# A change to a kernel

A Trainium2 kernel in Tile. Each change is traced through the code before it is run; then its result is given, and at the end why.

## The inputs

From the reference program:

~~~python
D_MODEL = 1024
BATCH = 1
SEQ = 512
DEPTH = 1
POOL_WINDOWS = (2, 4, 8, 16)
POOL_GROUPS = len(POOL_WINDOWS)
POOL_GROUP_W = 128
POOL_W = POOL_GROUPS * POOL_GROUP_W
N_HEADS = 8
HEAD_DIM = 64
N_KV_GROUPS = 2
HEADS_PER_GROUP = N_HEADS // N_KV_GROUPS
ATTN_W = N_HEADS * HEAD_DIM
KV_W = N_KV_GROUPS * HEAD_DIM
N_KV_SLOTS = 6
N_NSA_BRANCHES = 3
CMP_BLOCK = 32
CMP_STRIDE = 16
CMP_HIDDEN = 128
SEL_BLOCK = 64
N_SELECT = 16
WINDOW = 512
QUERY_CHUNK = 16
ROPE_THETA = 500000.0
ROT_DIM = HEAD_DIM // 4
N_MERGE = 2
D_FF = 2816
CONV_WIDTH = 3
IN_W = POOL_W + ATTN_W + N_KV_SLOTS * KV_W + N_HEADS * N_NSA_BRANCHES + N_MERGE * D_MODEL
RMS_EPS = 1e-6
NEG_INF = -1e30
SEL_FORCE = 1e9
kernel_name = "hybrid_pool_nsa_convffn"
_drawn_inputs = setup_inputs
def setup_inputs(seed: int = 0) -> dict:
    key = jax.random.key(seed)
    ks = jax.random.split(key, 20)
    f32 = jnp.float32
    def nrm(k, shape, s):
        return jax.random.normal(k, shape, f32) * s
    x = jax.random.normal(ks[0], (BATCH, SEQ, D_MODEL), f32)
    offsets = jax.random.randint(ks[1], (BATCH, 1), 0, 4096, dtype=jnp.int32)
    positions = (jnp.arange(SEQ, dtype=jnp.int32)[None, :] + offsets).astype(jnp.int32)
    return {
        "x": x,
        "positions": positions,
        "mix_norm_g": 1.0 + nrm(ks[2], (DEPTH, D_MODEL), 0.05),
        "w_in": nrm(ks[3], (DEPTH, D_MODEL, IN_W), D_MODEL ** -0.5),
        "q_norm_g": 1.0 + nrm(ks[4], (DEPTH, HEAD_DIM), 0.05),
        "k_norm_g": 1.0 + nrm(ks[5], (DEPTH, 3, HEAD_DIM), 0.05),
        "cmp_pe": nrm(ks[6], (DEPTH, 2, CMP_BLOCK, HEAD_DIM), 0.1),
        "cmp_w1": nrm(ks[7], (DEPTH, 2, CMP_BLOCK, HEAD_DIM, CMP_HIDDEN), (CMP_BLOCK * HEAD_DIM) ** -0.5),
        "cmp_w2": nrm(ks[8], (DEPTH, 2, CMP_HIDDEN, HEAD_DIM), CMP_HIDDEN ** -0.5),
        "pool_w": nrm(ks[9], (DEPTH, POOL_GROUPS, POOL_GROUP_W, POOL_GROUP_W), POOL_GROUP_W ** -0.5),
        "pool_scale": 1.0 + nrm(ks[10], (DEPTH, POOL_W), 0.1),
        "w_pool_out": nrm(ks[11], (DEPTH, POOL_W, D_MODEL), POOL_W ** -0.5),
        "w_nsa_out": nrm(ks[12], (DEPTH, ATTN_W, D_MODEL), ATTN_W ** -0.5),
        "w_out": nrm(ks[13], (DEPTH, D_MODEL, D_MODEL), D_MODEL ** -0.5),
        "ffn_norm_g": 1.0 + nrm(ks[14], (DEPTH, D_MODEL), 0.05),
        "w_up": nrm(ks[15], (DEPTH, D_MODEL, 2 * D_FF), D_MODEL ** -0.5),
        "conv_w": nrm(ks[16], (DEPTH, CONV_WIDTH, D_FF), CONV_WIDTH ** -0.5),
        "conv_b": nrm(ks[17], (DEPTH, D_FF), 0.01),
        "w_down": nrm(ks[18], (DEPTH, D_FF, D_MODEL), D_FF ** -0.5),
    }
def setup_inputs(seed=0):
    import zlib
    import numpy as np
    out = dict(_drawn_inputs(seed))
    spreads = {}
    factors = {'q_norm_g': 8.0, 'k_norm_g': 8.0, 'cmp_pe': 4.043, 'conv_b': 8.0}
    for name, (base, spread) in spreads.items():
        noise = np.random.default_rng([zlib.crc32(name.encode()), seed]).standard_normal(out[name].shape)
        drawn = base * np.exp(spread * noise) if base else spread * noise
        out[name] = jnp.asarray(drawn.astype(out[name].dtype))
    for name, factor in factors.items():
        out[name] = (out[name] * factor).astype(out[name].dtype)
    return out
~~~

## The kernel

This version passes the check below. Parts that the changes do not touch are left out, as marked.

~~~python
import math
from contextlib import ExitStack, contextmanager
import concourse.bass as bass
import concourse.tile as tile
from concourse import mybir
from concourse._compat import with_exitstack
F32 = mybir.dt.float32
F32R = mybir.dt.float32r
I32 = mybir.dt.int32
AF = mybir.ActivationFunctionType
ALU = mybir.AluOpType
AX = mybir.AxisListType.X
P = 128
T = 512
NT = 4
D = 1024
KD = 8
H = 8
DH = 64
NB = 31
FF = 2816
KF = 22
# ... lines 23 to 33 left out
for _n, _w in (("mixg", 8), ("ffng", 8), ("pscale", 4), ("convw", 66), ("convb", 22),
# ... lines 35 to 40 left out
for _n, _w in (("ident", 128), ("cmask", 128), ("valid", 4), ("recip", 64), ("inv", 8), ("mask", 512)):
    CST[_n] = (_o, _o + _w)
    _o += _w
NCST = CST["mask"][0]
# ... lines 45 to 50 stand in the diff
FILL = {f: (0, 0, 0, 0) for f in range(22)}
FILL.update({f: (0, 1, 0, 0) for f in range(3, 22)})
FILL[3] = (0, 4, 0, 0)
FILL.update({f: (0, 1, 1, 0) for f in range(8, 17)})
FILL.update({20: (0, 0, 0, 0), 21: (0, 0, 0, 0)})
# ... lines 56 to 61 left out
LANDS = (1.0, 1.0, 1.5, 1.5, 2.0, 2.0)
# ... lines 63 to 65 left out
def _span(x):
    ap = [list(v) for v in x.ap]
# ... lines 68 to 76 left out
def _cols(x):
    n = 1
    for _, c in list(x.ap)[1:]:
        n *= c
    return n
class Op:
    __slots__ = ("i", "eng", "calls", "cost", "tail", "land", "deps", "succ", "allocs", "tiles", "stream", "left",
                 "ready", "start", "fin", "due", "hand", "port")
    def __init__(self, i, eng, stream):
        self.i, self.eng, self.stream = i, eng, stream
        self.calls, self.cost, self.tail, self.land = [], 0.0, 0.0, 0
        self.deps, self.succ, self.allocs, self.tiles = set(), [], [], set()
        self.due, self.port = 0.0, False
class Engine:
    def __init__(self, plan, name):
        self.plan, self.name = plan, name
    def __getattr__(self, method):
        def call(*a, **kw):
            self.plan.note(self.name, method, a, kw)
        return call
class Plan:
    OUT = ("out", "accum_out", "ap")
    FIFO = ("wraw", "whi", "wlo")
    def __init__(self, nc, found):
        self.found, self.made, self.slot = found, [], {}
        self.real = {"PE": nc.tensor, "ACT": nc.scalar, "DVE": nc.vector, "POOL": nc.gpsimd, "SP": nc.sync}
        self.engines = [Engine(self, n) for n in ("PE", "ACT", "DVE", "POOL", "SP")]
        self.ops, self.tag, self.writes, self.reads, self.users = [], {}, {}, {}, {}
        self.caps, self.rank, self.count, self.psum, self.early = {}, {}, {}, set(), {}
        self.fine = set()
        self.stream, self.open, self.after = "m", None, []
        self.span, self.lead, self.base = [0, 0], LEAD, BASE
    def tile(self, pool, shape, dt, name, tag, bufs, psum=False):
        if self.found:
            if tag not in self.caps:
                for i in range(bufs):
                    pool.tile(self.found[2][tag, i], dt, name=tag, tag="%s.%d" % (tag, i), bufs=1)
            at = self.found[1][len(self.made)]
            t = pool.tile(list(shape), dt, name=name, tag="%s.%d" % (tag, at), bufs=1)
        else:
            t = pool.tile(list(shape), dt, name=name, tag=tag, bufs=bufs)
        n = t.tensor.name
        self.made.append((n, list(shape)))
        self.tag[n] = tag
        self.caps[tag] = bufs
        self.users[n] = []
        self.rank[n] = self.count.get(tag, 0)
        self.count[tag] = self.rank[n] + 1
        if psum:
            self.psum.add(n)
        return t
# ... lines 128 to 133 left out
    def unit(self):
        self.open = "new"
        yield
        self.open = None
    @contextmanager
    def behind(self, *ops):
        old, self.after = self.after, list(ops)
        yield
        self.after = old
    def last(self):
        return self.ops[-1]
    def note(self, eng, method, a, kw):
# ... lines 146 to 158 left out
        ins = [v for v in a[1:] if hasattr(v, "tensor")]
        ins += [v for k, v in kw.items() if k not in self.OUT and hasattr(v, "tensor")]
        op.calls.append((method, a, kw))
        cost, tail, land = self.price(eng, method, outs, ins, a, kw)
        op.cost += cost
        op.port |= eng == "POOL" and method[:6] == "tensor" or eng == "DVE" and not any(
            x.tensor.name in self.psum for x in ins)
        op.tail = tail
        op.land = max(op.land, land)
        if kw.get("accum_op") is not None:
            ins.append(outs[0])
        for x, w in [(x, False) for x in ins] + [(x, True) for x in outs]:
            n = x.tensor.name
            if n not in self.tag:
                continue
            r = (0, 999, 0, 1 << 30) if n in self.psum and n not in self.fine else _span(x)
            past = list(self.writes.get(n, ()))
            if w:
                past += self.reads.get(n, ())
            for o, q in past:
                if o is not op and r[0] < q[1] and q[0] < r[1] and r[2] < q[3] and q[2] < r[3]:
                    op.deps.add(o.i)
            (self.writes if w else self.reads).setdefault(n, []).append((op, r))
            if not self.users[n]:
                op.allocs.append(n)
            if op not in self.users[n][-1:]:
                self.users[n].append(op)
    def price(self, eng, method, outs, ins, a, kw):
        n = max(_cols(x) for x in outs + ins)
        if method == "dma_start":
            x = outs[0]
            size = x.ap[0][1] * _cols(x) * 4 if hasattr(x, "ap") else 0
            return (0.87 if eng == "POOL" else 0.45), 0.0, size * (1.75 if kw.get("accum_op") is not None else 1.0)
        if eng == "PE":
# ... lines 193 to 214 stand in the diff
    def run(self, key, reserve, land, rate=RATE, extra=EXTRA, fixed=None):
        ops = self.ops
        ahead = 0 if fixed else AHEAD
        engs = ("PE", "ACT", "DVE", "POOL", "SP")
        free = {t: [(0.0, "", i) for i in range(c)] for t, c in self.caps.items()}
        slot = self.slot if fixed else {}
        nxt = {t: 0 for t in self.FIFO}
        left = {n: len(u) for n, u in self.users.items()}
        clock = dict.fromkeys(engs, 0.0)
        port, now, line = [0.0, ""], [0.0], [0]
        queue = {e: [] for e in engs}
        count = dict.fromkeys(engs, 0)
        pool = {e: [] for e in engs}
        heads = {}
        for o in ops:
            o.left, o.ready, o.start, o.hand = len(o.deps), 0.0, None, []
            if o.eng == "PE":
                heads.setdefault(o.stream, []).append(o)
            elif not o.left:
                pool[o.eng].append(o)
        at = dict.fromkeys(heads, 0)
        done = {"m": 0.0, "f": 0.0}
        total = {s: sum(o.cost for o in l if s == "f" or self.span[0] <= o.i <= self.span[1]) for s, l in heads.items()}
        order = []
        def finish(o):
            for n in o.tiles:
                left[n] -= 1
                if not left[n]:
# ... lines 243 to 249 stand in the diff
            while True:
                act = [l for l in queue.values() if l and l[0][0] <= now[0]]
                t = min((l[0][0] for l in queue.values() if l and l[0][0] > now[0]), default=1e18)
                head = None
                if act:
                    l = min(act, key=lambda l: l[0][1])
# ... lines 256 to 262 left out
                if head:
                    o = head.pop(0)[2]
                    o.fin = t + land + (extra if o.eng == "POOL" else 0.0)
                    finish(o)
                    return True
        def when(o):
            t, seen = o.ready, {}
            for n in o.allocs:
                g = self.tag[n]
                seen[g] = k = seen.get(g, 0) + 1
                f = free[g]
                if fixed:
                    past = [x[0] for x in f if x[1:] == slot[n]]
                    if not past:
                        return None
                    t = max(t, past[0])
                    continue
                if g in nxt and self.rank[n] != nxt[g] or n in self.early and self.early[n] != line[0]:
                    return None
                if len(f) < k + (0 if g != "pg" else ahead if n in self.early else reserve if o.stream == "f" else 0):
                    return None
                t = max(t, min(f)[0] if k == 1 else sorted(f)[k - 1][0])
            return max(t, clock[o.eng], port[0] if o.port and o.eng != port[1] else 0.0)
        def pick(e):
            if fixed:
# ... lines 288 to 308 left out
        while len(order) < len(ops):
# ... lines 310 to 316 left out
            if best is None:
                raise RuntimeError("no order found: %d of %d" % (len(order), len(ops)))
            w, o = best
            o.start = w
            clock[o.eng] = w + o.cost
            if o.port:
                port[:] = [w + o.cost, o.eng]
            o.fin = w + o.cost + o.tail
            if o.land:
                queue[o.eng].append([w + o.cost + 0.7, o.land / rate, o])
            count[o.eng] += 1
            if o.eng == "PE":
                at[o.stream] += 1
                if o.stream == "f" or self.span[0] <= o.i <= self.span[1]:
                    done[o.stream] += o.cost / total[o.stream]
            else:
                pool[o.eng].remove(o)
            for n in o.allocs:
                g = self.tag[n]
                f = free[g]
                past = [x for x in f if x[1:] == slot[n]][0] if fixed else min(f)
                slot[n] = past[1:]
                f.remove(past)
                for u in self.users.get(past[1], ()):
                    u.hand.append(o)
                if g in nxt:
                    nxt[g] += 1
                if n in self.early:
                    line[0] += 1
            order.append(o)
            if not o.land:
                finish(o)
        settle(1e17)
        while settle(1e17):
            pass
        self.slot = slot
        return order, max(clock.values())
    def dues(self, order):
        lost, end, due = 0.0, 0.0, {}
        for o in order:
            if o.eng == "PE":
                lost += max(0.0, o.start - end)
                end = o.start + o.cost
                due[o.i] = o.start - lost + self.base
        for o in reversed(order):
            d = due.get(o.i, 1e9)
            for s in o.succ + o.hand:
                d = min(d, s.due - 0.06 - (o.fin - o.start))
            o.due = d
    def search(self, tries, reserve):
        for n, u in self.users.items():
            for o in u:
                o.tiles.add(n)
        for o in self.ops:
            for d in o.deps:
                self.ops[d].succ.append(o)
        key = [float(o.i) for o in self.ops]
        best = None
        for i in range(tries):
            order, _ = self.run(key, reserve, LANDS[i % len(LANDS)])
            self.dues(order)
            key = [o.due for o in self.ops]
            fixed = {e: [o for o in order if o.eng == e] for e in ("PE", "ACT", "DVE", "POOL", "SP")}
            spans = sum(self.run(key, 0, *trial, fixed)[1] for trial in TRIALS)
            if best is None or spans < best[0]:
                best = (spans, [o.i for o in order], self.slot)
        size, at = {}, {n: x[1] for n, x in best[2].items()}
# ... lines 384 to 397 left out
def hybrid_layer(ctx: ExitStack, tc: tile.TileContext, found, first, xT, pos, par, cst, poolw, w1, wa, wb, wf,
                 wpo, wno, wout, wup, wdn, wdz, out):
    nc = tc.nc
    pl = Plan(nc, found)
    PE, ACT, DVE, POOL, SP = pl.engines
    sb = ctx.enter_context(tc.tile_pool(name="sb", bufs=1))
    ps = ctx.enter_context(tc.tile_pool(name="ps", bufs=1, space=bass.MemoryType.PSUM, reuse_waits="tile"))
    dr = ctx.enter_context(tc.tile_pool(name="dr", bufs=1, space=bass.MemoryType.DRAM))
# ... lines 406 to 408 left out
    def page(name, shape=(P, T), dt=F32):
        return pl.tile(sb, shape, dt, name, "pg", PAGES)
    def soon(name, dt=F32):
        t = page(name, dt=dt)
        pl.early[t.tensor.name] = len(pl.early)
        return t
    def keep(name, shape, dt=F32, bufs=1):
        return pl.tile(sb, shape, dt, name, "t_" + name, bufs)
    def bank(tag, shape=(P, T)):
        return pl.tile(ps, shape, F32, tag, tag, {"mm": 2, "tr": 3, "av": 1, "sc": 1}[tag], psum=True)
    def split(dst_hi, dst_lo, src, scale=None):
        if scale is None:
            ACT.activation(dst_hi, src, AF.Copy)
            DVE.tensor_sub(dst_lo, src, f32(dst_hi))
        else:
            ACT.activation(dst_hi, src, AF.Copy, scale=scale)
            DVE.scalar_tensor_tensor(dst_lo, src, scale, f32(dst_hi), op0=ALU.mult, op1=ALU.subtract)
    def split_by_dma(hi, lo, x):
        ACT.activation(lo, x, AF.Copy, scale=-1.0)
        POOL.dma_start(lo, x, accum_op=ALU.add)
        ACT.activation(hi, x, AF.Copy)
    def ring(name, dt=F32):
        return pl.tile(sb, (P, 1024), dt, name, name, RINGS[name])
    def weights(ap, width, lo="d"):
        raw, hi, low = ring("wraw"), ring("whi", F32R), ring("wlo", F32R)
        SP.dma_start(raw[:, :width], ap)
        if lo == "d":
            ACT.activation(low[:, :width], raw[:, :width], AF.Copy, scale=-1.0)
            POOL.dma_start(low[:, :width], raw[:, :width], accum_op=ALU.add)
            ACT.activation(hi[:, :width], raw[:, :width], AF.Copy)
        else:
            if lo == "w":
                DVE.tensor_copy(hi[:, :width], raw[:, :width])
            else:
                ACT.activation(hi[:, :width], raw[:, :width], AF.Copy)
            DVE.tensor_sub(low[:, :width], raw[:, :width], f32(hi[:, :width]))
# ... lines 445 to 450 stand in the diff
            c = slice((k - koff) * P, (k - koff + 1) * P)
            with pl.unit():
                PE.matmul(pt, wh[:, c], xh[k], start=(k == first), stop=False)
                PE.matmul(pt, wh[:, c], xl[k], start=False, stop=False)
                PE.matmul(pt, wl[:, c], xh[k], start=False, stop=(k == nk - 1))
    def rsqrt(dst, v, tmp):
        y, a = dst, tmp
        DVE.tensor_copy(a, v.bitcast(I32))
        DVE.tensor_scalar(y.bitcast(I32), a, -0.5, 1597463007.0, op0=ALU.mult, op1=ALU.add)
        for _ in range(3):
            DVE.scalar_tensor_tensor(a, y, -0.5, y, op0=ALU.mult, op1=ALU.mult)
            DVE.tensor_mul(a, a, v)
            DVE.scalar_tensor_tensor(y, a, 1.5, y, op0=ALU.add, op1=ALU.mult)
# ... lines 464 to 471 left out
    def R(n):
        return pr[:, PAR[n][0]:PAR[n][1]]
    ident = C("ident")
    cmask = keep("mask", (P, T))
    mask = cmask.rearrange("p (a b) -> p a b", a=NT)
# ... lines 477 to 482 left out
    mixg = x0[:, 0:8]
# ... lines 484 to 488 left out
    pt = bank("mm")
    for i in range(8):
        PE.matmul(pt[:, 0:P], ones, ones, start=(i == 0), stop=(i == 7))
    xr, xh, xl = [None] * KD, [None] * KD, [None] * KD
# ... lines 493 to 500 left out
    def round_a(k):
        wh, wl = wak[k]
# ... lines 503 to 516 left out
    rb = keep("rb", (P, T))
    def norm_rstd(acc_tile, dst, tag):
        pt = bank(tag)
# ... lines 520 to 529 left out
        pt = bank(tag)
# ... lines 531 to 539 left out
        xh[k], xl[k] = page("xh", dt=F32R), page("xl", dt=F32R)
# ... lines 541 to 607 left out
    vv, gates = [None] * NT, keep("gates", (P, NT, 24))
    bw = []
    for c, (k0, k1) in enumerate(((0, 3), (3, 6), (6, 8))):
# ... lines 611 to 617 left out
    for t in range(NT):
        pt = bank("mm")
        tk = slice(t * P, (t + 1) * P)
        for k in range(KD):
            wh, wl = bw[k]
# ... lines 623 to 633 left out
        vv[t] = v
    b_done = pl.last()
    vg = keep("vg", (P, 2, 2, NT, 2))
    DVE.tensor_scalar(gates, gates, 1.0, 0.5, op0=ALU.add, op1=ALU.mult)
# ... lines 638 to 661 left out
    pl.span = [pl.last().i, 0]
    QT, KT = {}, {}
# ... lines 664 to 667 left out
    def qk_transpose(t):
        pt, pk = bank("tr", (P, 4, P)), bank("tr", (P, 2, P))
# ... lines 670 to 678 left out
        for g in range(2):
# ... lines 680 to 682 left out
            k0, k1 = (KT[s, a, g][:, j] for s in range(2))
# ... lines 684 to 695 left out
    def feature(i, hi, lo):
        wh, wl = weights(flat(wf[i]), 1024)
        pt = bank("mm")
# ... lines 699 to 701 left out
    gpy, thn = [None] * 8, [None] * 8
    tdr = [pl.tile(dr, (P, T), F32, "tdr", "tdr", 8) for _ in range(8)]
    gdr = [pl.tile(dr, (P, T), F32, "gdr", "gdr", 8) for _ in range(8)]
# ... lines 705 to 707 left out
    with pl.on("f"):
# ... lines 709 to 738 left out
        def gate(lst, f, base):
            pt = feature(base + f, xh, xl)
            lst[f] = page("th")
            DVE.tensor_mul(lst[f], pt, rb)
            ACT.activation(lst[f], lst[f], AF.Tanh, scale=0.5)
            if lst is thn:
                SP.dma_start(tdr[f], thn[f])
        def mix(gi):
            hi, lo = pooled[gi]
            pt = bank("mm")
            with pl.unit():
                PE.matmul(pt, pwh[:, gi], hi, start=True, stop=False)
                PE.matmul(pt, pwh[:, gi], lo, start=False, stop=False)
                PE.matmul(pt, pwl[:, gi], hi, start=False, stop=True)
            yh_, yl_ = page("yph", dt=F32R), page("ypl", dt=F32R)
            split(yh_, yl_, pt, pscale[:, gi:gi + 1])
            yph.append(yh_)
            ypl.append(yl_)
        def pool_out(c):
            wh, wl = weights(wpo[c].rearrange("p a k n -> p (a k n)"), 1024)
            for f in (2 * c, 2 * c + 1):
                o = (f % 2) * 512
                pt = bank("mm")
# ... lines 762 to 773 stand in the diff
            SP.dma_start(pw, poolw)
        split(pwh, pwl, pw)
        pool_in(0)
        gate(thn, 7, 14)
        pool_in(1)
        mix(0)
        gate(gpy, 0, 6)
        pool_in(2)
        mix(1)
        gate(gpy, 1, 6)
        pool_in(3)
        mix(2)
        gate(gpy, 2, 6)
# ... lines 787 to 799 left out
    for i in range(2):
# ... lines 801 to 809 left out
        pt = bank("tr")
# ... lines 811 to 818 left out
        pt = bank("tr")
# ... lines 820 to 824 left out
        th = keep("hth", (P, 2, NB), bufs=2)
# ... lines 826 to 845 left out
    ks = keep("kcsp", (64, 2, 2, DH), F32R)
# ... lines 847 to 849 left out
    vst = keep("vst", (P, 2, 2, P), F32R)
# ... lines 851 to 862 left out
        pt = bank("tr")
# ... lines 864 to 869 left out
    PTc = {g: pl.tile(sb, (P, 2, T), F32R, "ptc", "ptc", 1) for g in range(2)}
# ... lines 871 to 874 left out
        pt = bank("tr", (P, NT, 2, 2, 32))
# ... lines 876 to 891 left out
        ACT.activation(e, e, AF.Exp, scale=-1.0)
# ... lines 893 to 910 left out
    def scores(h, i):
        g, hh = divmod(h, 4)
        n = i + 1
        pt = bank("sc", (P, 4, 2, P)) if n > 2 else bank("tr", (P, 2, 2, P))
# ... lines 915 to 929 left out
        for b in range(2):
            ACT.activation(pp[b], pp[b], AF.Exp, bias=sm[:, 0, b:b + 1], scale=-1.0,
                           accum_out=sm[:, 1, b:b + 1])
# ... lines 933 to 952 left out
        for (b, r), pt in zip(parts, pts):
            hi, lo = PZ[b] if r == 2 else (pl.tile(sb, (P, T), F32R, "pt", "pt", 6) for _ in range(2))
# ... lines 955 to 979 left out
    def av_out(h):
# ... lines 981 to 986 left out
        ACT.activation(tmp[0:64], o[64:128], AF.Copy)
        DVE.tensor_add(x[c * 64:(c + 1) * 64], o[0:64], tmp[0:64])
        if c == 1:
            split(Oh[h // 2], Ol[h // 2], x)
# ... lines 991 to 996 left out
    cmp_softmax(0)
    scores(0, 3)
    extra = {(0, 1): lambda: cmp_transpose(0)}
# ... lines 1000 to 1005 stand in the diff
                scores(h + 1, i)
        steps = (lambda: nxt(3), lambda: transposes(h, (0, 0), (0, 1), (0, 2)), lambda: nxt(2), lambda: None,
                 lambda: nxt(1), lambda: transposes(h, (1, 0), (1, 1), (1, 2)),
                 lambda: av(h, 0), lambda: nxt(0), lambda: av(h, 1), lambda: av_out(h))
        for si, step in enumerate(steps):
# ... lines 1011 to 1016 stand in the diff
    def any_bank():
        turn[0] += 1
        return bank(("mm", "tr", "tr", "mm", "tr", "av")[turn[0] % 6])
    H2 = T // 2
    LO, HI = slice(0, H2), slice(H2, T)
    def sums_of(b1, b2):
        ta, tb = page("ta"), page("tb")
        DVE.tensor_sub(ta[:, :H2], b1[:, :H2], b1[:, H2:])
        DVE.scalar_tensor_tensor(ta[:, H2:], ta[:, :H2], -1.0, b2[:, H2:], op0=ALU.mult, op1=ALU.subtract)
        DVE.tensor_sub(tb[:, :H2], b2[:, H2:], b1[:, H2:])
        DVE.scalar_tensor_tensor(tb[:, H2:], ta[:, H2:], -1.0, b2[:, :H2], op0=ALU.mult, op1=ALU.subtract)
        return ta, tb
# ... lines 1029 to 1038 stand in the diff
                    PE.matmul(back(bank_[:, :H2]), w[:, c], back(x(k)), start=k0 and k == 0 and j == 0,
                              stop=k == nk - 1 and j == 2, skip_group_check=True)
    def raws(w, row, first, second, when):
        r1, r2 = soon("r1")[:, :w], soon("r2")[:, :w]
        with pl.behind(*when):
# ... lines 1044 to 1070 stand in the diff
            lo, hi = soon("sl", F32R)[:, :w], soon("sh", F32R)[:, :w]
            split_by_dma(hi, lo, x)
            return hi, lo
        if pre:
            a11, a12 = pair(), pair()
            split(*a11, rl)
            split(*a12, rh)
        else:
            a1 = ring("whi", F32R)[:, :2 * w], ring("wlo", F32R)[:, :2 * w]
            split(*a1, rg)
            a11, a12 = (tuple(q[:, i * w:(i + 1) * w] for q in a1) for i in range(2))
        s3 = soon("s3")[:, :w]
        DVE.tensor_add(s3, rl, r1)
        h5 = summed(r2)
        DVE.tensor_add(r1, r1, r2)
        h3 = summed(s3)
        DVE.tensor_add(rl, rl, r1)
        h1 = summed(r1)
        h2 = pair()
        split(*h2, rl)
# ... lines 1091 to 1110 stand in the diff
            done(0, LO)
            product(by, h3, mv(3, 0), False, nk)
            add(o1, HI, by, -1)
            done(1, HI)
            product(bq, h4, mv(1, 1), False, nk)
            add(o0, HI, bq, 1)
            done(0, HI)
            def end():
                product(by, h5, mv(3, 1), False, nk)
                add(o1, LO, by, -1)
# ... lines 1121 to 1146 stand in the diff
    def take(f):
        gh[f], gl[f] = page("gh", dt=F32R), page("gl", dt=F32R)
        split(gh[f], gl[f], x2[f], ffng[:, f:f + 1])
        if f:
            sq = page("sq")
            ACT.activation(sq, x2[f], AF.Square)
# ... lines 1153 to 1173 stand in the diff
    nh, nl, th, tl = {}, {}, {}, {}
    yh, yl = [None] * KF, [None] * KF
    tt, t2 = ([x[:, 0], x[:, 1], y] for x, y in
              ((pl.tile(sb, (P, 2, T), F32R, "th", n, 1), pl.tile(sb, (P, T), F32R, "th", "t_" + m, 1))
               for n, m in (("ptc", "vst"), ("t_cst", "mask"))))
    tt.append(page("th", dt=F32R))
    t3 = [pl.tile(sb, (P, T), F32R, n, "t_" + n, 1) for n in ("oraw", "ot")]
    b11 = [[pl.tile(sb, (P, T), F32R, "nh", "pt", 6) for _ in range(2)] for _ in range(2)]
    def halves(k):
        u = [page("xb"), page("xb")]
        for x, j in zip(u, (k, k + 4)):
            DVE.scalar_tensor_tensor(x, x2[j], ffng[:, j:j + 1], rb, op0=ALU.mult, op1=ALU.mult)
        c = slice((k % 2) * H2, (k % 2 + 1) * H2)
# ... lines 1187 to 1197 left out
        ACT.activation(t, pg, AF.Identity, scale=convw[:, f, 2:3], bias=convb[:, f:f + 1])
# ... lines 1199 to 1204 left out
    def split_y(f, y):
# ... lines 1206 to 1213 left out
        if f > LAST:
            k = (f - LAST) // 2
            for i, x in enumerate(sums_of(ylast[f - 1], y)):
                zh[k, i], zl[k, i] = page("zh", dt=F32R), page("zl", dt=F32R)
                split(zh[k, i], zl[k, i], x)
    def movy(i, half):
        c = slice(half * H2, (half + 1) * H2)
        if i < 2:
            return tuple((lambda k, q=q: q[LAST + 2 * k + i][:, c]) for q in (yh, yl))
        return tuple((lambda k, q=q: q[k, i - 2][:, c]) for q in (zh, zl))
    def up_plain(f):
        pts = []
        for s in range(2):
            wh, wl = weights(flat(wup[f, s]), 1024, "v" if f in DIRECT else "d")
            pt = any_bank()
# ... lines 1229 to 1235 stand in the diff
            if f == 0 and s == 0:
                norm_rstd(acc, rstd2, "tr")
        pg, pv = pts
        y, g = page("y"), page("fg")
        DVE.tensor_mul(g, pg, rb)
        t = conv(f, g, g)
        DVE.tensor_mul(y, pv, rb)
        DVE.tensor_mul(y, y, t)
        split_y(f, y)
    def mov(i, half):
        if i == 0:
            return (lambda k: nh[k]), (lambda k: nl[k])
        if i == 1:
            return tuple((lambda k, q=q: q[k + 4][:, half * H2:(half + 1) * H2]) for q in (nh, nl))
        return tuple((lambda k, q=q: q[k, i - 2][:, half * H2:(half + 1) * H2]) for q in (th, tl))
    held, fills = [], []
# ... lines 1252 to 1255 left out
        for _ in range(n):
            if fills:
                fills.pop(0)(free)
    def dn_group(g):
# ... lines 1260 to 1264 left out
        def part(pt, c, a, k0, k1):
            wh, wl = box[c]
            s = slice(a * n * P, (a + 1) * n * P)
            mm3(pt, wh[:, s], wl[:, s], yh, yl, a0 + k0, a0 + k1, koff=a0, nk=a1, first=a0)
        def one(c, a, free):
            if a == 0:
                load(c)
            pt = any_bank() if free else bank("sc", (P, 2, T))[:, 0]
            part(pt, c, a, 0, n)
            DVE.tensor_add(x2[2 * c + a], pt, x2[2 * c + a])
        def both(free):
            load(0)
            pts = any_bank(), any_bank()
            for k0, k1 in ((0, n - 1), (n - 1, n)):
                for a in range(2):
                    part(pts[a], 0, a, k0, k1)
            for a in range(2):
                DVE.tensor_add(x2[a], pts[a], x2[a])
        if g == 0:
            fills.extend((both, lambda free: None))
        for c in range(g == 0, 4):
# ... lines 1286 to 1292 stand in the diff
        g, y = page("fg"), page("y")
        product(bx, a11, mov(0, 0), True)
        begun.append(pl.last())
        ACT.activation(by[:, :H2], bx[:, :H2], AF.Copy)
        more = list(held)
        del held[:]
        if more:
            more[0]()
        fill(n1, f == PLAIN)
        product(by, h2, mov(2, 1), False)
        ACT.activation(u2, by[:, :H2], AF.Copy)
        if more:
            more[1]()
# ... lines 1306 to 1313 left out
        def end1():
            product(by, h5, mov(3, 1), False)
            DVE.tensor_copy(y[:, :H2], by[:, :H2])
        def end2():
            product(bq, h4, mov(1, 1), False)
            DVE.tensor_add(g[:, H2:], bq[:, :H2], u2)
            t = conv(f, g, g)
            DVE.scalar_tensor_tensor(y, y, -1.0, t, op0=ALU.mult, op1=ALU.mult)
            split_y(f, y)
        held.extend((end1, end2))
    for f in range(KF):
# ... lines 1325 to 1327 left out
        if f < PLAIN:
# ... lines 1329 to 1337 left out
    def put(f, c):
        if f > 5:
            SP.dma_start(out[f, :, c], x2[f][:, c])
        elif c == (LO if f % 2 else HI):
# ... lines 1342 to 1348 stand in the diff
        return pl.search(TRIES, RESERVE)
    pl.emit()
_INS = ["first", "xT", "pos", "par", "cst", "poolw", "w1", "wa", "wb", "wf", "wpo", "wno", "wout", "wup", "wdn", "wdz"]
def _layout(x, positions, mix_norm_g, w_in, q_norm_g, k_norm_g, cmp_pe, cmp_w1, cmp_w2, pool_w,
# ... lines 1353 to 1357 left out
    A["xT"] = x.T.reshape(KD, P, T)
    A["first"] = np.concatenate([f(mix_norm_g)[0].reshape(KD, P).T, A["xT"][0]], axis=1)
    p = f(positions)[0]
    cpos = np.zeros(P, p.dtype)
    idx = np.minimum(16 * np.arange(32) + 31, T - 1)
# ... lines 1363 to 1381 left out
    mask = np.zeros((P, NT, P), np.float32)
# ... lines 1383 to 1405 left out
    A["wf"] = np.concatenate([tiles(kv[:, 0]), tiles(kv[:, 1]), tiles(w_in[:, :512]),
                              tiles(w_in[:, 1816:])])
    for n_, w in (("wpo", w_pool_out), ("wno", w_nsa_out)):
        A[n_] = tiles(f(w)[0]).reshape(4, 2, P, 4, P).transpose(0, 2, 1, 3, 4)
    A["wout"] = tiles(f(w_out)[0])
    A["wup"] = tiles(f(w_up)[0]).reshape(2, KF, P, KD, P).transpose(1, 0, 2, 3, 4)
# ... lines 1412 to 1416 left out
def kernel(**inputs):
# ... lines 1418 to 1424 left out
    for _ in range(2):
        nc = _bacc.Bacc("TRN2", target_bir_lowering=False, num_devices=1)
        args = [nc.dram_tensor(n, a.shape, _mybir.dt.from_np(a.dtype), kind="ExternalInput").ap()
                for n, a in arrays.items()]
        args.append(nc.dram_tensor("out", (KD, P, T), F32, kind="ExternalOutput").ap())
# ... lines 1430 to 1432 left out
    got = r.results[0]["out"].reshape(D, T).T
    return _np.ascontiguousarray(got)[None]
~~~

## The check

Each version is built for the chip and then run in the instruction-level simulator with its race detector on. The run must end, and the outputs must be finite and agree with the reference within bounds. A version can fail by a data race, a semaphore race, a deadlock, NaN or inf, wrong values, a read of memory that it has not written, or a refusal by the build. The simulator fills memory that was never written with NaN and refuses most reads of bytes that still belong to an earlier tile. Tile gives a tile its slot at its first write; tiles of one tag take their slots in the order in which the code first writes them, while other ready work may be reordered; a deadlock over slots is found when the kernel is built. The race detector takes semaphore waits and drains, with what follows from them, as order. Queue order serves between TensorE's matmuls and transposes, except in the row-tile case below; on another engine it does not order a compute instruction's write after an earlier compute instruction's read, whatever the distance. It also counts as data races, when nothing orders them, two engines on one PSUM bank and 32-partition quadrant, reads included; two matmuls from different row tiles of one tiling mode into one bank and quadrant; and two Pool instructions in which different Q7 cores both read or both write the same 16 partitions, the cores being counted from each operand's start partition. A wait on an engine's compute instruction covers its earlier compute instructions. Most reads of SBUF or PSUM bytes last written under another tensor's name are refused, padding included.

## Change 1, to the kernel above

~~~diff
--- before.py
+++ after.py
@@ -45,6 +45,8 @@
 PAGES = 56
 RINGS = {"wraw": 3, "whi": 3, "wlo": 3}
 PLAIN = 3
+LATE = ((0, 1), (4, 5))
+WPLAIN = 1
 DIRECT = (0, 1, 3)
 GROUPS = (0, 3, 7, 11, 14)
 AT = (3, 8, 12, 16)
@@ -193,22 +195,23 @@
             n = _cols(a[2])
             c = max(n / 2250.0 + (0.005 if n < 300 else 0.0), 0.109)
             return c * (2 if method == "matmul" and a[1].dtype == F32 else 1), 0.17, 0
+        few = sum(_cols(x) == 1 for x in ins)
         if eng == "ACT":
-            c = 0.19 + n * 0.000835
-            if any(_cols(x) == 1 for x in ins):
-                c += 0.09
-            if kw.get("accum_out") is not None:
-                c += 0.19
+            c = 0.19 + n * 0.00085 + 0.095 * few
             if a[2] in (AF.Sin,):
                 c += 1.28
-            return c, 0.0, 0
+            if kw.get("accum_out") is not None:
+                return 0.30 + n * 0.0008, 0.2, 0
+            over = 0.115 if any(x.tensor.name in self.psum for x in ins) else 0.1
+            return c - over, over, 0
         if eng == "DVE":
             wide = [x for x in ins if _cols(x) > 1]
-            if method == "tensor_tensor_reduce":
-                return 0.24 + n * 0.00105, 0.0, 0
+            c = 0.155 + 0.06 * few
             if len(wide) > 1 or method == "tensor_reduce" or any(x.tensor.name in self.psum for x in wide):
-                return 0.15 + n * (0.00105 if method != "scalar_tensor_tensor" else 0.00114), 0.0, 0
-            return 0.2 + n * 0.00054, 0.0, 0
+                c += n * 0.00105
+            else:
+                c += n * 0.00054
+            return c - 0.085, 0.085, 0
         if method == "memset":
             return 0.1 + n * 0.0008, 0.0, 0
         return 0.12 + n * 0.0023, 0.0, 0
@@ -243,7 +246,7 @@
                     free[self.tag[n]].append((max(u.fin for u in self.users[n]) + 0.06, n, slot[n][1]))
             for s in o.succ:
                 s.left -= 1
-                s.ready = max(s.ready, o.start + o.cost if s.eng == o.eng and not o.land else o.fin + 0.06)
+                s.ready = max(s.ready, o.fin + 0.06 if s.eng != o.eng or o.land else o.start + o.cost if o.eng == "PE" else o.fin + 0.035)
                 if not s.left and s.eng != "PE":
                     pool[s.eng].append(s)
         def settle(limit):
@@ -445,6 +448,13 @@
         return hi, low
     def flat(ap):
         return ap.rearrange("p k n -> p (k n)")
+    def mm3_by(order, pt, wh, wl, xh, xl):
+        for j, k in enumerate(order):
+            c = slice(k * P, (k + 1) * P)
+            with pl.unit():
+                PE.matmul(pt, wh[:, c], xh[k], start=(j == 0), stop=False)
+                PE.matmul(pt, wh[:, c], xl[k], start=False, stop=False)
+                PE.matmul(pt, wl[:, c], xh[k], start=False, stop=(j == len(order) - 1))
     def mm3(pt, wh, wl, xh, xl, k0, k1, koff=0, nk=None, first=0):
         nk = k1 if nk is None else nk
         for k in range(k0, k1):
@@ -762,12 +772,8 @@
                 mm3(pt, wh[:, o:o + 512], wl[:, o:o + 512], yph, ypl, 0, 4)
                 DVE.scalar_tensor_tensor(gpy[f], gpy[f], 1.0, pt, op0=ALU.add, op1=ALU.mult)
                 SP.dma_start(gdr[f], gpy[f])
-        gate(thn, 0, 14)
-        gate(thn, 1, 14)
         gate(thn, 2, 14)
         gate(thn, 3, 14)
-        gate(thn, 4, 14)
-        gate(thn, 5, 14)
         gate(thn, 6, 14)
         pw = page("pw", (P, 4, P))
         with pl.behind(turned[1]):
@@ -1000,6 +1006,7 @@
     extra[4, 0] = lambda: cmp_transpose(1)
     extra.update({(1, 2 + 4 * r): (lambda r=r: cmp_scores(1, r)) for r in range(2)})
     extra[2, 4] = lambda: cmp_softmax(1)
+    marks = []
     for h in range(H):
         def nxt(i):
             if h + 1 < H:
@@ -1011,6 +1018,7 @@
             step()
             if (h, si) in extra:
                 extra[h, si]()
+            marks.append(pl.last())
     tail = pl.last()
     pl.span[1] = tail.i
     turn = [0]
@@ -1029,10 +1037,10 @@
     def back(x):
         n = x.ap[1][1]
         return bass.AP(tensor=x.tensor, offset=x.offset + n - 1, ap=[list(x.ap[0]), [-1, n]])
-    def product(bank_, a, b, k0, nk=4):
+    def product(bank_, a, b, k0, nk=4, ks=None):
         ah, al = a
         bh, bl = b
-        for k in range(nk):
+        for k in ks or range(nk):
             c = slice(k * P, (k + 1) * P)
             with pl.unit():
                 for j, (w, x) in enumerate(((ah, bh), (ah, bl), (al, bh))):
@@ -1044,27 +1052,35 @@
             SP.dma_start(r1, first)
             SP.dma_start(r2, second)
         return w, row, r1, r2
-    def raws_of(i):
-        if i < KF:
-            return raws(512, flat(wup[i, 0]), flat(wup[i, 1, :, 0:4]), flat(wup[i, 1, :, 4:8]), begun[-1:])
-        i -= KF
-        if i < 4:
-            return raws(512, flat(wdz[2 * i]), flat(wdz[2 * i + 1, :, 0:4]), flat(wdz[2 * i + 1, :, 4:8]), begun[-1:])
+    SEQ = ([("g", i) for i in range(len(LATE))] + [("o", p) for p in range(WPLAIN, 4)] + [("u", f) for f in range(PLAIN, KF)] + [("d", p) for p in range(4)])
+    def raws_of(key, sooner=0):
+        kind, i = key
+        when = begun[-1 - sooner:][:1]
+        if kind == "o":
+            return raws(512, flat(wout[i]), flat(wout[i + 4, :, 0:4]), flat(wout[i + 4, :, 4:8]), when)
+        if kind == "g":
+            a, b = (wf[14 + f] for f in LATE[i])
+            return raws(512, flat(a), flat(b[:, 0:4]), flat(b[:, 4:8]), when)
+        if kind == "u":
+            return raws(512, flat(wup[i, 0]), flat(wup[i, 1, :, 0:4]), flat(wup[i, 1, :, 4:8]), when)
+        return raws(512, flat(wdz[2 * i]), flat(wdz[2 * i + 1, :, 0:4]), flat(wdz[2 * i + 1, :, 4:8]), when)
     ahead = []
-    def seven(i, pre=False):
+    def seven(key, pre=False):
         if not ahead:
-            ahead.append(raws_of(i))
+            ahead.append(raws_of(key))
         w, row, r1, r2 = ahead.pop()
         if pre:
             rl, rh = soon("ra"), soon("rb")
-            with pl.behind(tail):
+            with pl.behind(*begun[-1:]):
                 SP.dma_start(rl, row[:, :w])
                 SP.dma_start(rh, row[:, w:])
         else:
             rg = ring("wraw")[:, :2 * w]
             SP.dma_start(rg, row)
             rl, rh = rg[:, :w], rg[:, w:]
-        ahead.append(raws_of(i + 1))
+        n = SEQ.index(key) + 1
+        if n < len(SEQ):
+            ahead.append(raws_of(SEQ[n], {"g": 3, "o": 3}.get(key[0], 0)))
         def pair():
             return soon("sh", F32R)[:, :w], soon("sl", F32R)[:, :w]
         def summed(x):
@@ -1091,20 +1107,31 @@
         DVE.tensor_add(rh, rh, rl)
         h4 = summed(rh)
         return [a11, a12, h1, h2, h3, h4, h5]
-    def seven_into(o0, o1, w, mv, nk, done, last):
+    def seven_into(o0, o1, w, mv, nk, done, last, scale=None):
         a11, a12, h1, h2, h3, h4, h5 = w
         bx, by = any_bank(), any_bank()
         def add(o, half, b, c):
+            if scale:
+                DVE.scalar_tensor_tensor(o[:, half], b[:, :H2], c * scale, o[:, half], op0=ALU.mult, op1=ALU.add)
+                return
             (DVE.tensor_add if c > 0 else DVE.tensor_sub)(o[:, half], o[:, half], b[:, :H2])
         product(bx, a11, mv(0, 0), True, nk)
+        if scale:
+            begun.append(pl.last())
         ACT.activation(by[:, :H2], bx[:, :H2], AF.Copy)
         if last:
             last()
         def rest():
             bq = any_bank()
-            product(bq, h1, mv(2, 0), True, nk)
-            add(o1, HI, bq, -1)
-            product(by, h2, mv(2, 1), False, nk)
+            if last or scale:
+                product(bq, h1, mv(2, 0), True, nk)
+                add(o1, HI, bq, -1)
+                product(by, h2, mv(2, 1), False, nk)
+            else:
+                for ks in (range(nk - 1), (nk - 1,)):
+                    product(bq, h1, mv(2, 0), True, nk, ks)
+                    product(by, h2, mv(2, 1), False, nk, ks)
+                add(o1, HI, bq, -1)
             add(o0, HI, by, 1)
             product(bx, a12, mv(1, 0), False, nk)
             add(o0, LO, bx, 1)
@@ -1121,26 +1148,117 @@
                 done(1, LO)
             return end
         return rest()
-    mh, ml, nots = [None] * KD, [None] * KD, []
-    for c in (0, 2, 1, 3):
-        wh, wl = weights(wno[c].rearrange("p a k n -> p (a k n)"), 1024, "v")
+    def homes():
+        l = [pl.tile(sb, (P, T), F32R, "zs", "pt", 6) for _ in range(6)]
+        for n in ("ptc", "t_cst"):
+            x = pl.tile(sb, (P, 2, T), F32R, "zs", n, 1)
+            l += [x[:, 0], x[:, 1]]
+        l += [pl.tile(sb, (P, T), F32R, "zs", "t_" + n, 1) for n in ("vst", "mask", "oraw", "ot")]
+        return l + [page("zs", dt=F32R) for _ in range(2)]
+    mixg = R("mixg")
+    begun, pre = [marks[-20]], {}
+    spare = homes()
+    wx = {}
+    for k in range(4):
+        u = [page("xu"), page("xu")]
+        for x, j in zip(u, (k, k + 4)):
+            with pl.behind(marks[-20]):
+                SP.dma_start(x, xT[j])
+            if k < 4:
+                ACT.activation(x, x, AF.Copy, scale=mixg[:, j:j + 1])
+            else:
+                DVE.tensor_scalar_mul(x, x, mixg[:, j:j + 1])
+        for i, x in enumerate(sums_of(*u)):
+            wx[k, i] = spare.pop(0), spare.pop(0)
+            with pl.behind(tail):
+                (split)(*wx[k, i], x)
+    def movx(i, half):
+        c = slice(half * H2, (half + 1) * H2)
+        if i < 2:
+            return tuple((lambda k, q=q: q[k + 4 * i][:, c]) for q in (xh, xl))
+        return tuple((lambda k, j=j: wx[k, i - 2][j][:, c]) for j in range(2))
+    gheld = []
+    def gate_pair(i):
+        a11, a12, h1, h2, h3, h4, h5 = seven(("g", i), False)
+        bx, by, bq = any_bank(), any_bank(), any_bank()
+        half = page("u1")
+        u2, u3 = half[:, :H2], half[:, H2:]
+        g, y = (page("th") for _ in range(2))
+        thn[LATE[i][0]], thn[LATE[i][1]] = g, y
+        product(bx, a11, movx(0, 0), True)
+        begun.append(pl.last())
+        ACT.activation(by[:, :H2], bx[:, :H2], AF.Copy)
+        more = list(gheld)
+        del gheld[:]
+        if more:
+            more[0]()
+        else:
+            product(bq, h1, movx(2, 0), True)
+        product(by, h2, movx(2, 1), False)
+        ACT.activation(u2, by[:, :H2], AF.Copy)
+        if more:
+            more[1]()
+            product(bq, h1, movx(2, 0), True)
+        product(bx, a12, movx(1, 0), False)
+        DVE.tensor_mul(g[:, LO], bx[:, :H2], rb[:, LO])
+        product(by, h3, movx(3, 0), False)
+        ACT.activation(u3, by[:, :H2], AF.Copy)
+        DVE.tensor_add(y[:, HI], bq[:, :H2], u3)
+        DVE.tensor_mul(y[:, HI], y[:, HI], rb[:, HI])
+        def end1():
+            product(by, h5, movx(3, 1), False)
+            DVE.tensor_mul(y[:, LO], by[:, :H2], rb[:, LO])
+            ACT.activation(y, y, AF.Tanh, scale=-0.5)
+        def end2():
+            product(bq, h4, movx(1, 1), False)
+            DVE.tensor_add(g[:, HI], bq[:, :H2], u2)
+            DVE.tensor_mul(g[:, HI], g[:, HI], rb[:, HI])
+            ACT.activation(g, g, AF.Tanh, scale=0.5)
+        gheld.extend((end1, end2))
+    for i in range(len(LATE)):
+        gate_pair(i)
+    tail = pl.last()
+    mh, ml, nots, ms = [None] * KD, [None] * KD, [], {}
+    zs, zl_ = {}, {}
+    spare = homes()
+    def m_sums(k):
+        for i, x in enumerate(sums_of(ms[k], ms[k + 4])):
+            zs[k, i], zl_[k, i] = spare.pop(0), spare.pop(0)
+            (split_by_dma if False else split)(zs[k, i], zl_[k, i], x)
+    if 1 and WPLAIN < 4:
+        pre["o", WPLAIN] = seven(("o", WPLAIN), True)
+    for ci, c in enumerate((0, 2, 1, 3)):
+        wh, wl = weights(wno[c].rearrange("p a k n -> p (a k n)"), 1024, "vvvv"[ci])
         for f in (2 * c, 2 * c + 1):
             o = (f % 2) * 512
             pt = any_bank()
             mm3(pt, wh[:, o:o + 512], wl[:, o:o + 512], Oh, Ol, 0, 4)
+            if gheld:
+                gheld.pop(0)()
             nots.append(pl.last())
-            m = page("tn")
-            with pl.behind(tail):
-                SP.dma_start(m, tdr[f])
+            m = ms[f] = thn[f] if f in sum(LATE, ()) else page("tn")
+            with pl.behind(marks[-30] if f in (0, 1, 4, 5) else tail):
+                if f not in sum(LATE, ()):
+                    SP.dma_start(m, tdr[f])
             DVE.scalar_tensor_tensor(m, m, 1.0, pt, op0=ALU.add, op1=ALU.mult)
-            gp = page("gp")
-            with pl.behind(tail):
-                SP.dma_start(gp, gdr[f])
-            DVE.tensor_add(m, m, gp)
+            if f in ():
+                POOL.dma_start(m, gdr[f], accum_op=ALU.add)
+            else:
+                gp = page("gp")
+                with pl.behind(tail):
+                    SP.dma_start(gp, gdr[f])
+                DVE.tensor_add(m, m, gp)
             mh[f], ml[f] = page("mh", dt=F32R), page("ml", dt=F32R)
-            split(mh[f], ml[f], m)
+            (split_by_dma if f in () else split)(mh[f], ml[f], m)
+            if f > 3 and WPLAIN < 4:
+                m_sums(f - 4)
             if len(nots) > 2:
                 tail = nots[-3]
+    def movm(i, half):
+        c = slice(half * H2, (half + 1) * H2)
+        if i < 2:
+            return tuple((lambda k, q=q: q[k + 4 * i][:, c]) for q in (mh, ml))
+        return tuple((lambda k, q=q: q[k, i - 2][:, c]) for q in (zs, zl_))
     x2, gh, gl = [None] * KD, [None] * KD, [None] * KD
     acc = page("acc")
     ffng = R("ffng")
@@ -1153,21 +1271,34 @@
             DVE.tensor_add(acc, acc, sq)
         else:
             ACT.activation(acc, x2[f], AF.Square)
-    begun, pre = [], {}
+    late = None
     for p in range(4):
-        if p == 2:
-            begun.append(tail)
-            pre[PLAIN] = seven(PLAIN, True)
+        if p == 2 and WPLAIN == 4:
+            pre["u", PLAIN] = seven(("u", PLAIN), True)
         for f in (p, p + 4):
             x2[f] = pl.tile(sb, (P, T), F32, "x2", "pp", 10)
-            with pl.behind(tail):
+            with pl.behind(begun[-min(len(begun), 2)]):
                 SP.dma_start(x2[f], xT[f])
-            wh, wl = weights(flat(wout[f]), 1024, "v")
+            if p >= WPLAIN:
+                continue
+            wh, wl = weights(flat(wout[f]), 1024, "vv"[f > 3])
             pt = any_bank()
-            mm3(pt, wh, wl, mh, ml, 0, KD)
+            mm3_by((0, 1, 4, 5, 2, 3, 6, 7), pt, wh, wl, mh, ml)
             tail = pl.last()
+            begun.append(tail)
             DVE.scalar_tensor_tensor(x2[f], pt, 0.5, x2[f], op0=ALU.mult, op1=ALU.add)
             take(f)
+        if p >= WPLAIN:
+            def done(i, c, p=p):
+                if c == (HI, LO)[i]:
+                    take(p + 4 * i)
+            w7 = pre.pop(("o", p), None) or seven(("o", p), False)
+            if p == 3:
+                pre["u", PLAIN] = seven(("u", PLAIN), True)
+            late = seven_into(x2[p], x2[p + 4], w7, movm, 4, done, late, 0.5)
+            tail = pl.last()
+    if late:
+        late()
     turn[0] = 17
     rstd2 = keep("rstd", (P, NT))
     convb = R("convb")
@@ -1229,7 +1360,10 @@
             if f == 0 and s == 1:
                 mm3(pt, wh, wl, gh, gl, 0, 5, nk=KD)
                 bcast_rstd(rstd2, rb, "tr")
-            mm3(pt, wh, wl, gh, gl, 5 if f == 0 and s == 1 else 0, KD)
+            if f == 0 and s == 0:
+                mm3_by((0, 1, 2, 4, 5, 6, 3, 7), pt, wh, wl, gh, gl)
+            else:
+                mm3(pt, wh, wl, gh, gl, 5 if f == 0 and s == 1 else 0, KD)
             pts.append(pt)
             if s == 0:
                 begun.append(pl.last())
@@ -1286,7 +1420,7 @@
             for a in range(2):
                 fills.append(lambda free, c=c, a=a: one(c, a, free))
     def up_fast(f, n1, n2, n3):
-        a11, a12, h1, h2, h3, h4, h5 = pre.get(f) or seven(f)
+        a11, a12, h1, h2, h3, h4, h5 = pre.get(("u", f)) or seven(("u", f))
         bx, by, bq = any_bank(), any_bank(), any_bank()
         half = [page("u1")]
         u2, u3 = half[0][:, :H2], half[0][:, H2:]
@@ -1342,7 +1476,7 @@
             SP.dma_start(out[f], x2[f])
     last = None
     for p in range(4):
-        w7 = seven(KF + p)
+        w7 = seven(("d", p))
         last = seven_into(x2[2 * p], x2[2 * p + 1], w7, movy, 4, lambda i, c, p=p: put(2 * p + i, c), last)
     last()
     if found is None:
~~~

### Trace

1. The diff in order, without judgement.
- Constants: `LATE` and `WPLAIN = 1`.
- `price`, and the `s.ready` line in `finish`: cost numbers only.
- `mm3_by`: the three-term product in a given k order.
- Feature stream: `gate(thn, …)` for 0, 1, 4, 5 is removed, so `tdr[0,1,4,5]` get no DMA.
- `marks`: one op per attention step.
- `product(ks=)`, `SEQ`, `raws_of(key, sooner)`, `seven(key)`: key bookkeeping and early pages.
- `seven_into(scale=)`: scaled adds, and a `ks` split when there is neither `last` nor `scale`.
- `homes`: tags `pt`, `ptc`, `t_cst`, `t_vst`, `t_mask`, `t_oraw`, `t_ot` and two pages, taken twice.
- `wx`, `movx`, `gate_pair`: gates 0, 1, 4, 5 through seven products, in `tr`/`mm`/`av` banks.
- `nots` loop: pending gate ends, `ms`, `m_sums`. Out projection: rows 1..3 by `seven_into`.
- Up and down: new keys.

2. Cost model. `price` and `s.ready` change the order `search` chooses, not the operands. Dependencies still come from `note`, and Tile generates the waits between engines. A different order alone removes no wait. Closed.

3. Key chain. Does each `seven` pop the raw weights of its own key? `SEQ` is g0, g1, o1, o2, o3, u3..u21, d0..d3. `seven(g0)` finds `ahead` empty, loads g0 and leaves g1; g1 leaves o1. `pre["o", 1]` consumes o1 and leaves o2. p=1 pops `pre`; p=2 consumes o2 and leaves o3; p=3 consumes o3 and leaves u3, then `pre["u", 3]` consumes u3 and leaves u4. `up_fast(3)` uses `pre`, and f=4 pops u4. f=21 leaves d0, and d3 stops at `n < len(SEQ)`. Closed.

4. `begun`. It starts as `[marks[-20]]`; `marks` holds 8 × 10 = 80 entries. `begun[-1 - sooner:][:1]` with sooner 3 on one entry gives that entry, since a slice does not raise. `begun[-min(len(begun), 2)]` is legal because `begun` is never empty. All these ops were noted earlier, so `behind` makes no forward edge. Closed.

5. Weight shapes. `wf` holds 1 + 1 + 4 + 16 = 22 tiles, as 3864 − 1816 = 2048 columns; gates use 14+f, at most 19 here. `flat(b[:, 0:4])` is 512 wide, equal to w. `wout[i + 4, :, 0:4]` with i at most 3 reaches 7. Closed.

6. Homes count. Six `pt`, two halves each of `ptc` and `t_cst`, four singles and two pages make 16. `wx` pops two for each of 4 × 2 sums: 16. `m_sums` runs for f = 4..7, also 16. In order c = 0, 2, 1, 3, f runs 0, 1, 4, 5, 2, 3, 6, 7; at f=4 `ms[0]` exists, and at f=6 `ms[2]` does. Closed.

7. Sign and algebra of `gate_pair`. `seven_into` gives o0 LO = bx(a11+a12), o0 HI = by after h2 plus bq(h1+h4), o1 HI = −(bq(h1) + by after h3), o1 LO = −by after h5. `gate_pair` sets g LO from bx and y HI from bq + u3, with bq read before `end2` adds h4. Then g HI = bq + u2 and y LO = by. y is negated, and `Tanh, scale=-0.5` restores it; g uses 0.5. `rb` multiplies each half once, as in `gate`. Closed.

8. Are the gates finished before `m` reads them? Pair 0's ends run inside pair 1. Pair 1's `end1` (y = `thn[5]`) pops after f=0's `mm3`, and `end2` (g = `thn[4]`) after f=1's. f=4 and f=5 follow. `m` overwrites that page in place, and `tdr[0,1,4,5]` are never read because `if f not in sum(LATE, ())` guards the DMA. Closed for data. Whether the omitted lines 384 to 397 accept four DRAM tiles that have no slot is not shown.

9. Inputs of the sums. `x` is DMA'd from `xT[j]`, then scaled by `R("mixg")`. `PAR` has "mixg", 8 wide; the fill of `par` is left out. A Copy with a per-partition scale is the form `split` already uses with `pscale`. `movx` pairs these with `xh`/`xl`, whose contents come from omitted lines.

10. Bank lifetimes. `turn` 1..3 gives tr, tr, mm for pair 0; 4..6 give tr, av, mm for pair 1. Pair 0's by and bq live until pair 1's `more`: three `tr`, two `mm` and one `av` at most. Turns 7 and 8 for f=0, 1 are `tr`, while pair 1 still holds `av` and `mm`. No cycle shows.

11. Accumulation onto engine-written data. `ACT.activation(by[:, :H2], …)` is followed by `product(by, h2, …, False)`. The Trainium skill's PSUM page says a ScalarE write leaves the written bits alone, and a matmul without `first_mm` adds only where a bit is set. So columns 0..255 of by need set bits. Pair 0's by is a `tr` bank last used by attention transposes; pair 1's is `av`. If a transpose bank were written by four separately started blocks, only the last 128 columns would keep their bits and U would be lost. The start flags are in omitted lines 933 to 979, so neither outcome is shown.

12. The same question for the out projection. Turns 15 and 16 are row 0's two tiles. p=1 takes 17 av, 18 mm, 19 tr; p=2 has by at 21 mm; p=3 at 24 mm. Both `mm` banks carried 512-column `mm3` groups or H2 products earlier, so bits 0..255 are set. After `turn[0] = 17`, plain up tiles rewrite all six banks (18..23). Closed.

13. `seven_into` with scale. `c * scale` is ±0.5, matching the former 0.5. `done` takes p at HI and p+4 at LO, the last half written of each. `late` runs inside the next call, and after p=3 by `late()`. f=0 is first into `take`, so `acc` is written before it is added to. The down projection's `ks` split passes `range(3)` then `(3,)`; start needs k == 0 and stop k == 3. Closed.

14. Tag reuse. `t_cst` goes to `homes` before `bcast_rstd(rstd2, …)`. If that helper read `ident` from the same tile, the plan would find no order, since a slot frees only after its last user. Its body and the definition of `C` are left out. `cmask` on `t_mask` serves attention, and the `wx` splits sit `behind(tail)`.

15. Space and engines. Every home tag already holds T-wide tiles in the passing kernel (`tt`, `t3`, `b11`), so slot sizes do not grow. `PAGES` stays 56; page pressure is decided by the search. No Pool operand touches PSUM.

16. Weighing. No printed line yields a fault. The riskiest new access is pair 0's accumulation onto by (step 11), then `t_cst` (step 14) and the unused `tdr` tiles (step 8). All three hang on omitted lines. The printed algebra, key chain and tile lifetimes close, with `if f not in sum(LATE, ())` and the order f = 0, 1, 4, 5 closing the gate reads. The forecast is a pass, with wrong values or a refused order as the remaining risk.

Verdict before the run: it passes the check (chance of passing: 66 in 100).

### Result

The version deadlocked.

~~~text
DeadlockException: Deadlock detected!
Tile tb_1704 (needed by I-7905, InstTensorScalarPtr from kernel.py::399) is waiting for a slot of tag 'pg.40' of pool 'sb' (bufs=1); all of that tag's slots are held by ta_1703.
Tile r1_1768 (needed by I-8046, InstDMACopy from kernel.py::399) is waiting for a slot of tag 'pg.23' of pool 'sb' (bufs=1); all of that tag's slots are held by sh_1716.
If the tiles on a line above must be live at the same time, raise bufs= for their tag or give some of them another tag.
  line 1564, in kernel: with _tile.TileContext(nc) as tc:
~~~

## Trying a fix

`tb_1704` wants `pg.40` for a TensorScalarPtr, I-7905, while `ta_1703` holds it. In `sums_of` the first write of `tb` in code order is `DVE.tensor_sub(tb[:, :H2], ...)`. `note` gives only that op the allocation. The `scalar_tensor_tensor` into `tb[:, H2:]` writes disjoint columns and reads `ta`, so it gets no dependency on it. When no page is free, the search may run it first, finish `ta`, then give `ta`'s page to the late allocator. In Tile the earlier half write needs the slot of the tile that it reads. `r1_1768` and `sh_1716` on `pg.23` are likely downstream, since products wait for the sums. The new `sums_of(*u)` calls likely expose this, their numbers just preceding the gate weights. Every later user must depend on the allocating op. Doing it in `note` also covers `u2`/`u3`, `g`/`y` and the shared `homes` tiles.

~~~diff
--- before.py
+++ after.py
@@ -184,4 +184,6 @@
             if not self.users[n]:
                 op.allocs.append(n)
+            elif op is not self.users[n][0]:
+                op.deps.add(self.users[n][0].i)
             if op not in self.users[n][-1:]:
                 self.users[n].append(op)
~~~

With the edge, no user of a tile is planned before the op that takes its slot, so `tb` is placed while `ta` is still unfinished and cannot receive its page. The edge always points to an earlier noted op, so it makes no cycle. It adds no tile. The search now finds another order; with 56 pages it may find none, or the deadlock may have hidden wrong values in the accumulation onto `by`. A pass is somewhat more likely than not. Chance of passing: 66 in 100.

The patched version gave wrong values.

~~~text
output 0 (1, 512, 1024): relative error 4.664e-02 (under 2e-2 is asked for); farthest at (0, 346, 509): -2.7723422050476074 for -2.394418716430664
~~~

### A second try, on top of the first

The deadlock is gone; the first patch leaves wrong values that it hid: relative error 4.664e-02, farthest at (0, 346, 509). Step 11 names the likely fault. In `gate_pair`, ScalarE copies `bx` into `by[:, :H2]`, and `product(by, h2, ..., False)` adds only where written bits are set. Turns 2 and 5 give `by` a `tr` and the `av` bank. Before the change, 512-column products for `wno` and `wout` came before such use; now attention's matmuls, in left-out lines, likely precede it. Several starts there would leave only the last block's bits, so the copied sum is overwritten. Token 346 is column 90 of the HI half, in keeping with that. A started matmul over these columns before the copy sets the bits. The out projection's `by` is always `mm`, which has had such writes.

~~~diff
--- before.py
+++ after.py
@@ -1190,4 +1190,6 @@
         product(bx, a11, movx(0, 0), True)
         begun.append(pl.last())
+        PE.matmul(by[:, :H2], a11[0][:, :P], movx(0, 0)[0](0), start=True, stop=True,
+                  skip_group_check=True)
         ACT.activation(by[:, :H2], bx[:, :H2], AF.Copy)
         more = list(gheld)
~~~

The added matmul starts the bank, sets the bits of columns 0 to 255 on all partitions, and leaves finite data that the copy then replaces, so both gate pairs keep the copied sum whatever attention left. Its operands are those of the product just issued, and the copy depends on it through `by`. It takes `by` slightly earlier on TensorE, which changes the searched order. The remaining risks are a slot deadlock and another source of the error in left-out lines. Chance of passing: 77 in 100.

The patched version passed the check.

The run confirms both patches together: no deadlock and values within bounds, with nothing run on a chip. The started matmul cures the lost sum, which the tries placed partly by a guess at left-out attention lines. The dependency cures the slot fault but over-orders: "Every later user must depend on the allocating op" is false, since booking at whichever write runs first would do. The edge binds only the planner, which gives up some sound orders of writes to disjoint parts. `seven_into` and `up_fast` also add onto a copied `by`, guarded only by earlier writes of its bank.

## Why change 1 failed

Two rules decide. Tile takes a slot at the first write in emitted order, so the write that runs first has to be the one that books it. `sums_of` and the booking line also stand in the passing kernel, where only the chosen order protected them.

The other rule is in the Trainium skill's PSUM page: a ScalarE write leaves the written bits alone, and a matmul without `first_mm` adds only where the bit is set. In the passing kernel the full-width products for `wno` and `wout` came before any such `by`. Which bits attention left clear in the banks of the gate pairs is inferred from the cure, since those lines are left out.

On a chip. The build stops while the instructions are being ordered, so no program exists and nothing reaches a chip.

The trace in hindsight. Step 2 went wrong: "A different order alone removes no wait. Closed." It checked data dependencies but not the slot plan. It never asked whether the op recorded in `op.allocs` is the first one to run.

Step 15 rightly left page pressure to the search, but did not ask whether the search's slot plan is sound. Step 16 declared the "tile lifetimes" closed. Its "No printed line yields a fault" was false too, since the booking line and `sums_of` are both printed. Step 6 counted the new `sums_of` results without opening the function. Which order the search would choose could not be worked out by hand, but the possibility could.

Step 11 asked the right second question and left it open, and step 16 ranked it first. The last run bears it out: a started matmul into `by` before the copy brought the values within bounds. Which of the two gate pairs lost its sum was not separated. The other two risks of step 16, `t_cst` and the unused `tdr` tiles, did not stop the patched version. The counts in steps 3, 6 and 10 hold.

To carry over. When a change alters costs or adds calls under a planner that fixes slots in advance, check each tile written in disjoint parts: whichever part runs first must be the one that books the slot, above all if it also reads the tile whose slot may be passed on. When a matmul adds onto a copied value, check which earlier matmul set the bits of those columns in that bank.
